# A change to a kernel

A Trainium2 kernel in raw Bass. Each change is traced through the code before it is run; then its result is given, and at the end why.

## The inputs

From the reference program:

~~~python
D_MODEL = 2048
BATCH = 1
SEQ = 256
DEPTH = 1
CHUNK = 64
MEM_LEN = 256
MIX = D_MODEL
EPS = 1e-6
NEG = -1e30
MLA_HEADS = 6
MLA_NOPE = 128
MLA_ROPE = 64
MLA_V = 128
MLA_Q_RANK = 512
MLA_KV_RANK = 256
ROPE_THETA = 10000.0
Q_BLOCK = 128
SSM_INNER = 768
SSM_HEAD_DIM = 64
SSM_HEADS = SSM_INNER // SSM_HEAD_DIM
SSM_GROUPS = 2
SSM_STATE = 128
SSM_CONV = 4
SSM_CONV_DIM = SSM_INNER + 2 * SSM_GROUPS * SSM_STATE
SWA_HEADS = 8
SWA_KV_HEADS = 2
SWA_HEAD_DIM = 64
SWA_WINDOW = 128
SWA_WINDOW_CHUNKS = SWA_WINDOW // CHUNK
X_HEADS = 4
X_HEAD_DIM = 128
D_FF = 5632
FFN_CONV = 3
MLA_COLS = MLA_Q_RANK + MLA_KV_RANK + MLA_ROPE
SSM_COLS = SSM_INNER + SSM_CONV_DIM + SSM_HEADS
SWA_COLS = (SWA_HEADS + 2 * SWA_KV_HEADS) * SWA_HEAD_DIM
IN_COLS = MLA_COLS + SSM_COLS + SWA_COLS
OUT_COLS = MLA_HEADS * MLA_V + SSM_INNER + SWA_HEADS * SWA_HEAD_DIM
kernel_name = "hybrid_mla_ssd_swa_stream_encoder"
~~~

The reference program's inputs, by name, type and shape:

~~~text
x: float32 [1, 256, 2048]
mem: float32 [1, 256, 2048]
positions: int32 [1, 256]
norm_mix: float32 [1, 2048]
w_in: float32 [1, 2048, 3660]
mla_q_norm: float32 [1, 512]
mla_w_uq: float32 [1, 512, 1152]
mla_kv_norm: float32 [1, 256]
mla_w_ukv: float32 [1, 256, 1536]
mla_out_norm: float32 [1, 768]
ssm_conv_w: float32 [1, 4, 1280]
ssm_conv_b: float32 [1, 1280]
ssm_dt_bias: float32 [1, 12]
ssm_a_log: float32 [1, 12]
ssm_d: float32 [1, 12]
ssm_norm: float32 [1, 768]
swa_sinks: float32 [1, 8]
swa_out_norm: float32 [1, 512]
w_out: float32 [1, 2048, 2048]
norm_cross: float32 [1, 2048]
norm_mem: float32 [1, 2048]
cross_wq: float32 [1, 2048, 512]
cross_wkv: float32 [1, 2048, 1024]
cross_wo: float32 [1, 512, 2048]
norm_ffn: float32 [1, 2048]
ffn_w_up: float32 [1, 2048, 11264]
ffn_conv_w: float32 [1, 3, 11264]
ffn_conv_b: float32 [1, 11264]
ffn_w_down: float32 [1, 5632, 2048]
norm_final: float32 [2048]
~~~

## The kernel

This version passes the check below. Parts that the changes do not touch are left out, as marked.

~~~python
from contextlib import ExitStack
import numpy as np
import concourse.bass as bass
from concourse import mybir
F32, F32R, I32 = mybir.dt.float32, mybir.dt.float32r, mybir.dt.int32
ALU, ACT, AX = mybir.AluOpType, mybir.ActivationFunctionType, mybir.AxisListType
P = 128
T = 256
TT = T // P
D = 2048
KD = D // P
M = 256
EPS = 1e-6
NEG = -1e30
FF = 5632
FT = FF // P
RING = 3
CH = 2048
MLA_H, NOPE, ROPE, VD = 6, 128, 64, 128
SSM_H, SSM_P = 12, 64
SWA_H, SWA_D = 8, 64
X_H, X_D = 4, 128
COL_KR, COL_Z, COL_XBC, COL_DT, COL_Q = 768, 832, 1600, 2880, 2892
N_XK, N_XV, N_CQ, N_KRDT, N_XBC, N_QKV, N_ZA, N_U, N_ZB, N_OUT, N_WQ, N_WO, N_FFN = 0, 4, 8, 14, 15, 25, 31, 34, 38, 41, 57, 61, 65
# ... lines 25 to 36 stand in the diff
def constant_table():
    c = np.zeros((P, C_ALL), np.float32)
    c[:, C_ID:C_ID + P] = np.eye(P)
    c[:, C_ONE:C_ONE + P] = 1.0
    q = np.arange(P)
    for base, window in ((C_MLA, 99), (C_SWA, 2)):
        for t, (lo, nk) in enumerate(((0, P), (P, T))):
# ... lines 44 to 56 left out
def products(n):
    extra = {N_U: 3, N_U + 1: 3, N_U + 2: 6, N_U + 3: 1}
    return n + 1 + sum(v for m, v in extra.items() if m <= n)
class Signal:
    def __init__(self, sem):
        self.sem, self.n = sem, 0
class Engine:
    def __init__(self, eng):
        self.eng, self.last = eng, None
    def mark(self, ins, signal):
        ins.then_inc(signal.sem, 1)
        signal.n = signal.n + 1
        self.last = signal
    def settle(self):
        self.eng.wait_ge(self.last.sem, self.last.n)
def encoder(nc, x, mem, positions, norm_mix, w_in, mla_q_norm, mla_w_uq, mla_kv_norm, mla_w_ukv, mla_out_norm,
            ssm_conv_w, ssm_conv_b, ssm_dt_bias, ssm_a_log, ssm_d, ssm_norm, swa_sinks, swa_out_norm, w_out,
            norm_cross, norm_mem, cross_wq, cross_wkv, cross_wo, norm_ffn, ffn_w_up, ffn_conv_w, ffn_conv_b,
            ffn_w_down, norm_final, table, out):
    ctx = ExitStack()
    with ctx:
        def sb(name, shape, dt=F32):
            return ctx.enter_context(nc.sbuf_tensor(name, shape, dt))
        signals = {}
        def S(name):
            if name not in signals:
                signals[name] = Signal(ctx.enter_context(nc.semaphore(name)))
            return signals[name]
# ... lines 85 to 87 left out
        uh = sb("uh", [P, KD, T], F32R)
        ul = sb("ul", [P, KD, T], F32R)
        ch = sb("ch", [P, 6, T], F32R)
        cl = sb("cl", [P, 6, T], F32R)
        tab = sb("tab", [P, C_ALL])
        vecs = sb("vecs", [P, V_ALL])
        small = sb("small", [P, 112])
        arena = sb("arena", [P, 20400])
        bank = [ctx.enter_context(nc.psum_tensor(f"bank{i}", [P, 512], F32)) for i in range(8)]
        ident, ones = tab[:, C_ID:C_ID + P], tab[:, C_ONE:C_ONE + P]
        def at(off, *shape):
            size = int(np.prod(shape))
            v = arena[:, off:off + size]
            if len(shape) == 2:
                v = v.rearrange("p (a b) -> p a b", b=shape[1])
            if len(shape) == 3:
                v = v.rearrange("p (a b c) -> p a b c", b=shape[1], c=shape[2])
            return v
        kxT = at(0, X_H, M)
        vx = at(1024, TT, 512)
        cosT, sinT = at(2048, T), at(2304, T)
# ... lines 109 to 120 left out
        v_tok = at(10496, TT, P)
# ... lines 122 to 125 left out
        x_tok = at(16128, TT, 768)
        cbm = at(17664, 2, 384)
        dec = at(18432, 4, 384)
        qn = at(13568, MLA_H, T)
        kn = at(15104, MLA_H, T)
        vm = at(16640, TT, MLA_H * VD)
        qr = at(18176, 3, T)
        rot = at(18944, T)
        sq_mla = at(13568, 6 * T)
        mems, xs, junk = at(2560, TT, D), at(6656, TT, D), at(10752, D)
# ... lines 136 to 142 stand in the diff
        q_x = at(4096, X_H, T)
        craw, cacc = at(10240, 4, T), at(11264, 4, T)
        sil, prod = at(12288, T), at(12544, T)
        gfin = at(13568, D)
        s_ss, s_var, s_std, s_r, s_t = 0, 2, 4, 6, 8
        s_dcol, s_sink, s_nsink = 10, 16, 24
# ... lines 149 to 154 stand in the diff
        block = ctx.enter_context(nc.Block())
        def tail(t):
            return {0: (0, P), 1: (P, T)}[t]
        @block.sync
        def _(sp):
            def raw_free(n):
                sp.wait_ge(S("lo_ready").sem, n - RING + 1)
            def load(n, src, shape, slot=None, off=0):
                slot = n % RING if slot is None else slot
                size = int(np.prod(shape))
                dst = raw[:, slot, off:off + size]
                if len(shape) == 2:
                    dst = dst.rearrange("p (a b) -> p a b", b=shape[1])
                    sp.dma_start(dst, src).then_inc(S(f"raw_landed{slot}").sem, 16)
                else:
                    dst = dst.rearrange("p (a b c) -> p a b c", b=shape[1], c=shape[2])
# ... lines 171 to 179 stand in the diff
                sp.dma_start(xs[:, t, :], x[0, t * P:(t + 1) * P, :]).then_inc(S("x_landed").sem, 16)
            sp.dma_start(posi.bitcast(I32), positions[0].partition_broadcast(P)).then_inc(S("pos_landed").sem, 16)
            sp.dma_start(small[:, s_dall:s_dall + SSM_H], ssm_d[0].partition_broadcast(P)).then_inc(S("params_landed").sem, 16)
            sp.dma_start(small[:, s_sink:s_sink + SWA_H], swa_sinks[0].partition_broadcast(P)).then_inc(S("params_landed").sem, 16)
            sp.dma_start(row12[:, 0:1], ssm_dt_bias.rearrange("l h -> h l")).then_inc(S("params_landed").sem, 16)
            sp.dma_start(row12[:, 1:2], ssm_a_log.rearrange("l h -> h l")).then_inc(S("params_landed").sem, 16)
            raw_free(3)
# ... lines 187 to 190 left out
            def load_columns(first, count, w, col):
                v = rows(w)
                with sp.Fori(0, count // RING) as i:
                    for s in range(RING):
                        n = first + s
                        sp.wait_ge(S("lo_ready").sem, i * RING + (n - RING + 1))
                        load(n, v[:, :, bass.ds(i * (RING * P) + (col + s * P), P)], (KD, P))
                for s in range(count // RING * RING, count):
                    raw_free(first + s)
                    load(first + s, v[:, :, col + s * P:col + (s + 1) * P], (KD, P))
            load_columns(N_CQ, 6, w_in, 0)
            raw_free(N_KRDT)
            slot = raw[:, N_KRDT % RING, :].rearrange("p (k c) -> p k c", c=P)
            for lo_, hi_, col in ((0, ROPE, COL_KR), (ROPE, ROPE + SSM_H, COL_DT)):
                sp.dma_start(slot[:, :, lo_:hi_], rows(w_in)[:, :, col:col + hi_ - lo_]).then_inc(
# ... lines 206 to 211 left out
            def load4(n, parts):
                raw_free(n)
                off = 0
                for src, k, h, e in parts:
                    dst = raw[:, n % RING, off:off + k * h * e].rearrange("p (k h e) -> p k h e", h=h, e=e)
                    for kt in range(k):
                        sp.dma_start(dst[:, kt], src[:, kt]).then_inc(S(f"raw_landed{n % RING}").sem, 16)
# ... lines 219 to 230 left out
            sp.wait_ge(S("out_done").sem, A_X)
            for t in range(TT):
                sp.dma_start(hres[:, t, :], x[0, t * P:(t + 1) * P, :]).then_inc(S("residual_landed").sem, 16)
# ... lines 234 to 239 left out
            sp.wait_ge(S("mix_added").sem, 8)
            sp.dma_start(gfin[:, :], norm_final.partition_broadcast(P)).then_inc(S("gfin_landed").sem, 16)
            with sp.Fori(0, GROUPS) as i:
                for c in range(GROUP):
                    n = N_FFN + c
                    sp.wait_ge(S("lo_ready").sem, i * GROUP + (n - RING + 1))
                    if c < 8:
                        col = (c % 2) * FF + (c // 2) * P
# ... lines 248 to 251 left out
            for cb in range(4):
                for t in range(TT):
                    sp.wait_ge(S(f"out_ready{t}").sem, cb + 1)
                    sp.dma_start(out[0, t * P:(t + 1) * P, cb * 512:(cb + 1) * 512],
                                 hwork[:, t, cb * 512:(cb + 1) * 512]).then_inc(S("out_stored").sem, 16)
            sp.wait_ge(S("out_stored").sem, 16 * TT * 4)
# ... lines 258 to 260 left out
        def _(act):
            a = Engine(act)
            def split(n, i=None, per=GROUP):
                act.wait_ge(S(f"raw_landed{n % RING}").sem, landed_at(n, i, per))
                if i is not None or n >= RING:
                    before = products(n - RING)
                    act.wait_ge(S("products_done").sem, before if i is None else i * per + before)
                a.mark(act.copy(hi[:, n % RING, :], raw[:, n % RING, :]), S("hi_ready"))
            def token_root(name):
                act.wait_ge(S(f"{name}_var").sem, 1)
                a.mark(act.activation(small[:, s_std:s_std + 2], small[:, s_var:s_var + 2], ACT.Sqrt), S(f"{name}_std"))
            def block_squares(name, added, base):
                for cb in range(4):
                    for t in range(TT):
                        act.wait_ge(S(added).sem, base + TT * cb + t + 1)
# ... lines 276 to 279 left out
                token_root(name)
            def token_hi(name, g, g_col, b):
                act.wait_ge(S(f"{name}_turned").sem, g + 1)
                for k in (2 * g, 2 * g + 1):
                    a.mark(act.activation(uh[:, k, :], bank[b][:, (k % 2) * T:(k % 2 + 1) * T], ACT.Copy,
                                          scale=vecs[:, g_col + k:g_col + k + 1]), S(f"{name}_hi"))
            def squares(name, src, sq, n):
                a.settle()
                a.mark(act.activation(sq[:, 0:n * T], src.rearrange("p a b -> p (a b)"), ACT.Square), S(f"{name}_sq"))
# ... lines 289 to 291 left out
            def feature_hi(name, src, n, dst_h, g_col):
                act.wait_ge(S(f"{name}_scaled").sem, 1)
                for k in range(n):
                    a.mark(act.activation(dst_h[:, k, :], src[:, k, :], ACT.Copy,
                                          scale=vecs[:, g_col + k:g_col + k + 1]), S(f"{name}_hi"))
            def attend_exp(j):
                act.wait_ge(S("negmax_ready").sem, j + 1)
                st = stat[:, j % 2, :]
                if j < A_MLA:
                    for t in range(TT):
                        act.activation(st[:, 4 + t:5 + t], small[:, s_sink + j:s_sink + j + 1], ACT.Exp, bias=st[:, t:t + 1])
                for t in range(TT):
# ... lines 304 to 307 left out
            def attend_turned(j):
# ... lines 309 to 312 left out
                a.mark(act.copy(pts[:, j % 2, 0:w], bank[5 + j % 2][:, 0:w]), S("probsT_copied"))
            def attend_out(pair):
                act.wait_ge(S("out_done").sem, 2 * pair + 2)
                if pair < A_MLA // 2:
                    ins = act.copy(o_swa[:, pair, :], bank[7][:, 0:T])
                elif pair < A_X // 2:
                    k = 2 * pair - A_MLA
                    ins = act.copy(o_mla[:, k:k + 2, :], bank[7][:, :].rearrange("p (a b) -> p a b", b=T))
                else:
                    k = 2 * pair - A_X
                    ins = act.copy(ch[:, k:k + 2, :], bank[7][:, :].rearrange("p (a b) -> p a b", b=T))
                a.mark(ins, S("out_copied"))
            def wait_product(n):
                act.wait_ge(S("products_done").sem, products(n))
# ... lines 327 to 336 stand in the diff
            act.dma_start(vrows[0:40, 1, :], ssm_conv_w[0].rearrange("k (r c) -> (k r) c", c=P)).then_inc(consts, 16)
# ... lines 338 to 365 stand in the diff
                        act.wait_ge(S("products_done").sem, products(n - 1))
                        token_hi("x", g, V_MIX, X_BANKS[g])
                split(n + 2)
            wait_product(N_XV + 3)
            for g in (6, 7):
                token_hi("x", g, V_MIX, X_BANKS[g])
            for n in range(N_CQ, N_CQ + 6):
                split(n + 2)
                take(n, n % 3, cq_raw[:, n - N_CQ, :])
            split(N_KRDT + 2)
            wait_product(N_KRDT)
            b = bank[N_KRDT % 3]
            a.mark(act.copy(krT[0:64, :], b[0:64, 0:T]), S("kr_parts"))
            a.mark(act.copy(krT[64:128, :], b[0:64, 0:T]), S("kr_parts"))
            a.mark(act.copy(dt_rows[0:SSM_H, 0, :], b[64:64 + SSM_H, 0:T]), S("tile_taken"))
            squares("cq", cq_raw[:, 0:4, :], sq_cq, 4)
            squares("ckv", cq_raw[:, 4:6, :], sq_ckv, 2)
            def conv_first(n):
# ... lines 384 to 387 left out
                a.mark(act.activation(convacc[:, n % RING, :], bank[n % 3][:, 0:T], ACT.Identity,
                                      scale=vecs[:, V_CW + 30 + c:V_CW + 31 + c], bias=vecs[:, V_CB + c:V_CB + c + 1]), S("conv_first"))
                a.mark(act.copy(convraw[:, n % RING, :], bank[n % 3][:, 0:T]), S("tile_taken"))
# ... lines 391 to 394 left out
            def take_x_tok(b):
                act.wait_ge(S("xbc_turned").sem, b + 1)
                for k in range(2):
                    a.mark(act.copy(x_tok[:, :, (2 * b + k) * P:(2 * b + k + 1) * P],
                                    bank[3 + b][:, k * T:(k + 1) * T].rearrange("p (t c) -> p t c", c=P)), S("x_tok_ready"))
            for n in range(N_XBC, N_XBC + 10):
                split(n + 2)
# ... lines 402 to 411 left out
                if n == 24:
                    feature_hi("cq", cq_raw, 4, ch, V_CQ)
# ... lines 414 to 443 left out
            def take_u(n):
# ... lines 445 to 448 left out
                for m, dst in enumerate(dsts):
                    act.wait_ge(S("products_done").sem, first + m + 1)
                    a.mark(act.copy(dst, bank[(first + m) % 3][:, 0:T]), S("tile_taken"))
# ... lines 452 to 508 left out
            def ffn_group(i, last=False):
# ... lines 510 to 514 left out
                for c in range(GROUP):
# ... lines 516 to 520 left out
                    if c < 8:
                        s, v, k = c % 4, c % 2, c // 2
                        act.wait_ge(S("products_done").sem, at_turn(products(n), GROUP))
# ... lines 524 to 540 left out
            for cb in range(4):
                c = slice(cb * 512, (cb + 1) * 512)
                a.mark(act.activation(hwork[:, 0, c], hwork[:, 0, c], ACT.Copy, scale=small[:, s_r:s_r + 1]), S("out_ready0"))
        @block.vector
        def _(dve):
            d = Engine(dve)
            step = S("vector_step")
            def go(ins, signal=None):
                d.mark(ins, signal or step)
                d.settle()
            def split(n, i=None, per=GROUP):
                v = n + 1
                dve.wait_ge(S("hi_ready").sem, v if i is None else i * per + v)
                if i is not None or n >= RING:
                    before = products(n - RING)
                    dve.wait_ge(S("products_done").sem, before if i is None else i * per + before)
                d.mark(dve.tensor_tensor(lo[:, n % RING, :], raw[:, n % RING, :], hi[:, n % RING, :].bitcast(F32), ALU.subtract),
                       S("lo_ready"))
            def newton(r, v, t, last=None):
                go(dve.tensor_tensor(t, r, r, ALU.mult))
                go(dve.tensor_tensor(t, t, v, ALU.mult))
                go(dve.tensor_scalar(t, t, -0.5, 1.5, ALU.mult, ALU.add))
                go(dve.tensor_tensor(r, r, t, ALU.mult), last)
            def token_rsqrt(name, last=None):
                v, sd = small[:, s_var:s_var + 2], small[:, s_std:s_std + 2]
                r, t_ = small[:, s_r:s_r + 2], small[:, s_t:s_t + 2]
                go(dve.tensor_scalar(v, small[:, s_ss:s_ss + 2], 1.0 / D, EPS, ALU.mult, ALU.add), S(f"{name}_var"))
                dve.wait_ge(S(f"{name}_std").sem, 1)
                go(dve.reciprocal(r, sd))
                newton(r, v, t_, last)
            def token_scale(name, src, dst):
                for q in range(4):
                    for t in range(TT):
                        c = slice(q * 512, (q + 1) * 512)
                        d.mark(dve.tensor_scalar(dst[:, t, c], src[:, t, c], small[:, s_r + t:s_r + t + 1], None, ALU.mult),
                               S(f"{name}_scaled"))
            def tile_squares(name, src):
                go(dve.tensor_tensor_reduce(junk_v, src[:, 1, :], src[:, 1, :], 1.0, 0.0, ALU.mult, ALU.add,
                                            small[:, s_ss + 1:s_ss + 2]))
                dve.wait_ge(S(f"{name}_ss").sem, 1)
# ... lines 581 to 586 stand in the diff
                    d.mark(dve.scalar_tensor_tensor(out=ul[:, k, :], in0=bank[b][:, (k % 2) * T:(k % 2 + 1) * T],
                                                    scalar=vecs[:, g_col + k:g_col + k + 1], in1=uh[:, k, :].bitcast(F32),
                                                    op0=ALU.mult, op1=ALU.subtract), S(f"{name}_lo"))
            def feature_var(name, b, tmp, dim):
                dve.wait_ge(S(f"{name}_ss").sem, 1)
                go(dve.tensor_scalar(tmp[:, 0, :], bank[b][:, 0:T], 1.0 / dim, EPS, ALU.mult, ALU.add), S(f"{name}_var"))
            def feature_scale(name, src, n, tmp):
# ... lines 594 to 596 left out
                go(dve.tensor_tensor(src, src, tmp[:, 1, :].unsqueeze(1).to_broadcast([P, n, T]), ALU.mult), S(f"{name}_scaled"))
            def feature_lo(name, src, n, dst_h, dst_l, g_col):
                dve.wait_ge(S(f"{name}_hi").sem, n)
                for k in range(n):
                    d.mark(dve.scalar_tensor_tensor(out=dst_l[:, k, :], in0=src[:, k, :], scalar=vecs[:, g_col + k:g_col + k + 1],
                                                    in1=dst_h[:, k, :].bitcast(F32), op0=ALU.mult, op1=ALU.subtract), S(f"{name}_lo"))
            def attend_mask(j):
# ... lines 604 to 608 left out
                if j < A_X:
                    col, scale = (C_SWA, SWA_D ** -0.5) if j < A_MLA else (C_MLA, (NOPE + ROPE) ** -0.5)
                    go(dve.scalar_tensor_tensor(out=s[:, 0:w], in0=b[:, 0:w], scalar=scale, in1=tab[:, col:col + w],
                                                op0=ALU.mult, op1=ALU.add), S("scores_taken"))
                else:
                    go(dve.tensor_scalar(s[:, 0:w], b[:, 0:w], X_D ** -0.5, None, ALU.mult), S("scores_taken"))
                for t in range(TT):
# ... lines 616 to 618 left out
                if j < A_MLA:
                    d.settle()
                    d.mark(dve.tensor_scalar(st[:, 0:2], st[:, 0:2], small[:, s_nsink + j:s_nsink + j + 1], None, ALU.min), S("negmax_ready"))
            def attend_norm(j):
                s, st = ssb[:, j % 2, :], stat[:, j % 2, :]
                dve.wait_ge(S("exp_done").sem, j + 1)
                if j < A_MLA:
                    go(dve.tensor_tensor(st[:, 2:4], st[:, 2:4], st[:, 4:6], ALU.add))
                go(dve.reciprocal(st[:, 6:8], st[:, 2:4]))
                for t in range(TT):
# ... lines 629 to 650 stand in the diff
            go(dve.tensor_scalar(kk, ang, float(1 / (2 * np.pi)), magic, ALU.mult, ALU.add))
            go(dve.tensor_scalar(kk, kk, -magic, None, ALU.add))
            go(dve.tensor_scalar(kl, kk, magic * 2.0 ** 12, None, ALU.add))
            go(dve.tensor_scalar(kl, kl, -magic * 2.0 ** 12, None, ALU.add))
            go(dve.tensor_tensor(kk, kk, kl, ALU.subtract))
            rest = 2 * np.pi
            for _ in range(4):
                e = 2.0 ** (np.floor(np.log2(rest)) - 10)
                part = float(np.floor(rest / e) * e)
                rest -= part
                go(dve.scalar_tensor_tensor(out=ang, in0=kl, scalar=-part, in1=ang, op0=ALU.mult, op1=ALU.add))
                go(dve.scalar_tensor_tensor(out=ang, in0=kk, scalar=-part, in1=ang, op0=ALU.mult, op1=ALU.add))
            lim = 3.1415925
            go(dve.tensor_scalar(kk, ang, lim, -lim, ALU.min, ALU.max), S("angles_ready"))
# ... lines 665 to 672 stand in the diff
                if n > N_XV:
                    for g in (2 * (n - N_XV) - 2, 2 * (n - N_XV) - 1):
                        dve.wait_ge(S("products_done").sem, products(n - 1))
                        token_lo("x", g, V_MIX, X_BANKS[g])
                split(n + 2)
            dve.wait_ge(S("products_done").sem, products(N_XV + 3))
# ... lines 679 to 685 stand in the diff
                go(dve.tensor_copy(small[rows_, s_dcol:s_dcol + 6],
                                   small[rows_, s_dall:s_dall + SSM_H].rearrange("p (t s) -> p t s", s=2)[:, :, half]))
            go(dve.tensor_scalar(small[:, s_nsink:s_nsink + SWA_H], small[:, s_sink:s_sink + SWA_H], -1.0, None, ALU.mult))
            for n in range(N_CQ, N_CQ + 6):
                split(n + 2)
            split(N_KRDT + 2)
            def conv_rest(n):
                c = n - N_XBC
                dve.wait_ge(S("tile_taken").sem, TAKEN_XBC + c + 1)
                s = n % RING
                for k in (1, 2, 3):
                    col = V_CW + 10 * (3 - k) + c
                    go(dve.scalar_tensor_tensor(out=convacc[:, s, k:T], in0=convraw[:, s, 0:T - k], scalar=vecs[:, col:col + 1],
                                                in1=convacc[:, s, k:T], op0=ALU.mult, op1=ALU.add),
# ... lines 700 to 702 left out
            for n in range(N_XBC, N_XBC + 10):
                split(n + 2)
                if n == 15:
                    dve.wait_ge(S("tile_taken").sem, TAKEN_XBC)
                    go(dve.tensor_scalar(r0, r0, row12[:, 0:1], None, ALU.add))
                    go(dve.tensor_scalar(r2, r0, -1.0, None, ALU.mult))
# ... lines 709 to 717 left out
                if n == 19:
                    dve.wait_ge(S("dt_ln").sem, 1)
                    go(dve.tensor_tensor(r3, r3, acum[H, :], ALU.add))
                    go(dve.tensor_tensor(r3, r3, r1, ALU.mult))
                    go(dve.tensor_tensor(r3, r3, r2, ALU.mult))
                    go(dve.tensor_tensor(r0, r0, r3, ALU.add))
                if n == 20:
                    dve.wait_ge(S("a_exp").sem, 1)
                    go(dve.tensor_scalar(r1, r0, row12[:, 2:3], -1.0, ALU.mult, ALU.mult))
                    for t in range(TT):
                        go(dve.tensor_tensor_scan(acum[H, t * P:(t + 1) * P], tab[H, C_ONE:C_ONE + P], r1[:, t * P:(t + 1) * P], 0.0,
                                                  ALU.mult, ALU.add))
                    go(dve.tensor_scalar(r2, acum[H, :], -1.0, None, ALU.mult))
# ... lines 731 to 777 left out
            def take_vm(t):
                dve.wait_ge(S("products_done").sem, products(N_U + 2) + t + 1)
                d.mark(dve.tensor_copy(vm[:, t, 0:512], bank[3][:, :]), S("vm_ready"))
                d.mark(dve.tensor_copy(vm[:, t, 512:768], bank[4][:, 0:256]), S("vm_ready"))
            for n in range(N_SSD, N_OUT + 1):
# ... lines 783 to 790 left out
                if n == N_U + 2:
                    rotate(krT)
                    for k in range(2):
                        dve.wait_ge(S("tile_taken").sem, TAKEN_U + 7 + k)
                        rotate(qr[:, k, :])
                if n == N_U + 3:
                    dve.wait_ge(S("tile_taken").sem, TAKEN_U + 9)
# ... lines 798 to 834 left out
            for cb in range(4):
                dve.wait_ge(S("products_done").sem, products(N_OUT + 12 + cb))
# ... lines 837 to 861 left out
            for n in range(N_WO, N_WO + 4):
                split(n + 2)
                dve.wait_ge(S("products_done").sem, products(n))
# ... lines 865 to 873 left out
            def ffn_group(i, last=False):
                def at_turn(v, per):
                    return i * per + v
                for c in range(GROUP):
# ... lines 878 to 882 left out
                    if c < 8:
                        s, v, k = c % 4, c % 2, c // 2
                        dve.wait_ge(S("fconv_raw").sem, at_turn(c + 3, 8))
                        for tap in (1, 2):
                            col = at_turn(v * FT + k + (V_FW + (2 - tap) * 2 * FT), 4)
# ... lines 888 to 895 left out
                    if c >= 9:
                        for cb in ((c - 9,) if c < 11 else (2, 3)):
                            dve.wait_ge(S("products_done").sem, at_turn(products(N_FFN + 8 + cb), GROUP))
# ... lines 899 to 921 left out
            for cb in range(4):
                c = slice(cb * 512, (cb + 1) * 512)
                d.mark(dve.tensor_scalar(hwork[:, 1, c], hwork[:, 1, c], small[:, s_r + 1:s_r + 2], None, ALU.mult), S("out_ready1"))
        @block.tensor
        def _(pe):
            done = S("products_done").sem
# ... lines 928 to 937 left out
            def tile_product(n, b, cols=P, mid=None, lo_signal=None):
                s = n % RING
                for k in range(KD):
                    if k == KD // 2 and mid:
                        mid()
                    if lo_signal and k % 2 == 0:
                        pe.wait_ge(S(lo_signal).sem, k + 2)
                    last = three(bank[b][0:cols, 0:T], hi[:, s, k * P:k * P + cols], lo[:, s, k * P:k * P + cols],
                                 uh[:, k, :], ul[:, k, :], k == 0, k == KD - 1)
                last.then_inc(done, 1)
            def row_product(n, xh, xl, k0, b0, start, stop, signal=True, ks=range(4), mid=None):
                s = n % RING
                for t in range(TT):
                    if t == 1 and mid:
                        mid()
                    for k in ks:
                        last = three(bank[b0 + t][:, :], hi[:, s, k * 512:(k + 1) * 512], lo[:, s, k * 512:(k + 1) * 512],
                                     xh[:, k0 + k, t * P:(t + 1) * P], xl[:, k0 + k, t * P:(t + 1) * P],
                                     start and k == ks[0], stop and k == ks[-1], stationary_x=True)
# ... lines 957 to 968 stand in the diff
                    last = pe.matmul(bank[b][:, 0:T], ones, sq[:, k * T:(k + 1) * T], start=(k == 0), stop=(k == n - 1))
                last.then_inc(S(f"{name}_ss").sem, 1)
            def scores(j):
                b = bank[3 + j % 2]
                if j >= 2:
                    pe.wait_ge(S("scores_taken").sem, j - 1)
# ... lines 975 to 982 left out
                else:
                    h = j - A_X
                    pairs = [(q_x[:, h, :], kxT[:, h, :])]
                for t in range(TT):
                    c0, c1 = span(j, t)
                    for m, (q, k) in enumerate(pairs):
                        last = pe.matmul(b[:, c0:c1], q[:, t * P:(t + 1) * P], k[:, 0:c1 - c0], start=(m == 0), stop=(m == len(pairs) - 1))
                last.then_inc(S("scores_done").sem, 1)
            def turn_probs(j):
# ... lines 992 to 995 left out
                for src, dst in blocks:
                    last = pe.transpose(bank[5 + j % 2][:, dst:dst + P], ssb[:, j % 2, src:src + P], ident)
                last.then_inc(S("probsT_done").sem, 1)
            def head_out(j):
# ... lines 1000 to 1008 left out
                for kt, q0, q1, c, start, stop in parts_:
                    if j < A_MLA:
                        r, g = 64 * (j % 2), j // 4
                        v, o = v_tok[:, kt, 64 * g:64 * g + 64], bank[7][r:r + 64, q0:q1]
                    else:
                        h = j - A_MLA if j < A_X else j - A_X
                        v, o = (vm if j < A_X else vx)[:, kt, h * P:(h + 1) * P], bank[7][:, T * (j % 2) + q0:T * (j % 2) + q1]
                    last = pe.matmul(o, v, pts[:, j % 2, c:c + q1 - q0], start=start, stop=stop)
                last.then_inc(S("out_done").sem, 1)
# ... lines 1018 to 1055 stand in the diff
                pe.wait_ge(S("tile_taken").sem, TAKEN_XBC + n - N_XBC - 2)
                tile_product(n, n % 3, mid=mid)
            def turn_x(b):
                pe.wait_ge(S("xbc_ready").sem, 2 * b + 2)
                for k in (2 * b, 2 * b + 1):
                    for t in range(TT):
                        o = (k % 2) * T + t * P
                        last = pe.transpose(bank[3 + b][:, o:o + P], xbcT[:, k, t * P:(t + 1) * P], ident)
                last.then_inc(S("xbc_turned").sem, 1)
            for n in range(N_XBC, N_QKV + 2):
# ... lines 1066 to 1068 left out
                if n == 22:
                    pe.wait_ge(S("dt_rows_ready").sem, 1)
                    pe.wait_ge(S("ckv_var").sem, 1)
                    for k, (row, t) in enumerate(((0, 0), (0, 1), (2, 0), (2, 1), (3, 0))):
                        last = pe.transpose(bank[6][:, 12 * k:12 * k + 12], dt_rows[0:SSM_H, row, t * P:(t + 1) * P],
                                            tab[0:SSM_H, C_ID:C_ID + SSM_H])
                    last.then_inc(S("dt_turned").sem, 1)
                if n in (22, 23, 24):
                    pe.wait_ge(S("vx_ready").sem, 2)
# ... lines 1078 to 1086 left out
            def spread(h):
# ... lines 1088 to 1091 left out
                pe.matmul(bank[3 + h % 2][:, 0:T], tab[0:SSM_H, C_ID + h:C_ID + h + 1].to_broadcast([SSM_H, P]), acum[0:SSM_H, :],
# ... lines 1093 to 1106 left out
            def latent_tile(index, w0, wcols, k0, kn_, s):
                pe.wait_ge(S("tile_taken").sem, TAKEN_U + index - 2)
                b = bank[(products(N_U - 1) + index) % 3]
                for k in range(kn_):
                    o = w0 + k * wcols
                    last = three(b[:, 0:T], hi[:, s, o:o + P], lo[:, s, o:o + P], ch[:, k0 + k, :], cl[:, k0 + k, :], k == 0, k == kn_ - 1)
                last.then_inc(done, 1)
            def latent_values(t, s):
                for b, c0, c1 in ((3, 0, 512), (4, 512, 768)):
                    for k in range(2):
                        o = k * MLA_H * VD
                        last = three(bank[b][:, 0:c1 - c0], hi[:, s, o + c0:o + c1], lo[:, s, o + c0:o + c1],
                                     ch[:, 4 + k, t * P:(t + 1) * P], cl[:, 4 + k, t * P:(t + 1) * P], k == 0, k == 1,
                                     stationary_x=True)
                last.then_inc(done, 1)
            for n in range(N_SSD, N_OUT):
# ... lines 1123 to 1128 left out
                if n == N_PAIR:
                    pe.wait_ge(S("tile_taken").sem, TAKEN_XBC + 16)
                    for t in range(TT):
                        last = pe.transpose(bank[7][:, t * P:(t + 1) * P], swa_v[:, t * P:(t + 1) * P], ident)
                    last.then_inc(S("v_turned").sem, 1)
# ... lines 1134 to 1155 left out
                elif n < N_U:
                    pe.wait_ge(S("tile_taken").sem, TAKEN_XBC + n - N_XBC - 2)
# ... lines 1158 to 1182 left out
                else:
                    pe.wait_ge(S("tile_taken").sem, TAKEN_U + 15 + (n - N_ZB) - 2)
# ... lines 1185 to 1196 left out
            for m, g in enumerate(OUT_ORDER):
# ... lines 1198 to 1200 left out
                for cb in range(4):
                    ready(n)
                    if n == N_OUT + 1:
                        pe.wait_ge(S("tile_taken").sem, TAKEN_U + 18)
# ... lines 1205 to 1209 left out
            for g in range(8):
                turn_group("hx", hwork, g, g)
            for n in range(N_WQ, N_WQ + 4):
# ... lines 1213 to 1215 left out
                if n == N_WQ + 3:
                    pe.wait_ge(S("tile_taken").sem, TAKEN_U + 19)
                    both(turn_probs, A_X // 2)
                def mid():
                    if n == N_WQ + 2:
                        pe.wait_ge(S("tile_taken").sem, TAKEN_U + 20)
# ... lines 1222 to 1224 left out
                tile_product(n, n % 3, mid=mid)
            pe.wait_ge(S("tile_taken").sem, TAKEN_U + 22)
# ... lines 1227 to 1240 left out
            for g in range(8):
                turn_group("hf", hwork, g, g)
            pe.wait_ge(S("hf_lo").sem, 16)
            with pe.Fori(0, GROUPS) as i:
                for c in range(8):
# ... lines 1246 to 1248 left out
                    tile_product(n, c % 2)
                for c in (8, 9):
                    pe.wait_ge(S("gated_lo").sem, i * 4 + 3)
                    ready(N_FFN + c, i, GROUP)
                    row_product(N_FFN + c, ch, cl, 0, FFN_BANKS[c - 8], True, False, signal=False, ks=range(3))
                pe.wait_ge(S("gated_lo").sem, i * 4 + 4)
                for c in (8, 9):
                    row_product(N_FFN + c, ch, cl, 0, FFN_BANKS[c - 8], False, True, ks=range(3, 4))
                for c in (10, 11):
                    ready(N_FFN + c, i, GROUP)
# ... lines 1259 to 1270 stand in the diff
def z_bank(n):
    return n % 3 if n < N_U else (n - N_ZB + 1) % 3
def pair_of(n):
    if N_PAIR <= n < N_PAIR + A_MLA // 2:
        return n - N_PAIR
    if N_ZB <= n < N_OUT:
# ... lines 1277 to 1285 left out
_INS = ['x', 'mem', 'positions', 'norm_mix', 'w_in', 'mla_q_norm', 'mla_w_uq', 'mla_kv_norm', 'mla_w_ukv',
        'mla_out_norm', 'ssm_conv_w', 'ssm_conv_b', 'ssm_dt_bias', 'ssm_a_log', 'ssm_d', 'ssm_norm', 'swa_sinks',
        'swa_out_norm', 'w_out', 'norm_cross', 'norm_mem', 'cross_wq', 'cross_wkv', 'cross_wo', 'norm_ffn',
# ... lines 1289 to 1306 left out
~~~

## The check

Each version is built for the chip and then run in the instruction-level simulator with its race detector on. The run must end, and the outputs must be finite and agree with the reference within bounds. A version can fail by a data race, a semaphore race, a deadlock, NaN or inf, wrong values, a read of memory that it has not written, or a refusal by the build. The simulator fills memory that was never written with NaN and refuses most reads of bytes that still belong to an earlier tile. The race detector takes semaphore waits and drains, with what follows from them, as order. Queue order serves between TensorE's matmuls and transposes, except in the row-tile case below; on another engine it does not order a compute instruction's write after an earlier compute instruction's read, whatever the distance. It also counts as data races, when nothing orders them, two engines on one PSUM bank and 32-partition quadrant, reads included; two matmuls from different row tiles of one tiling mode into one bank and quadrant; and two Pool instructions in which different Q7 cores both read or both write the same 16 partitions, the cores being counted from each operand's start partition. A wait on an engine's compute instruction covers its earlier compute instructions. Most reads of SBUF or PSUM bytes last written under another tensor's name are refused, padding included.

## Change 1, to the kernel above

~~~diff
--- before.py
+++ after.py
@@ -25,12 +25,13 @@
 GROUP = 12
 GROUPS = FT // 4
 LAST = N_FFN + GROUP * GROUPS
-V_MIX, V_CROSS, V_MEM, V_FFN, V_CQ, V_CKV, V_MLA, V_SSM, V_SWA, V_CB = 0, 16, 32, 48, 64, 68, 70, 76, 82, 86
-V_ROWS_A = 96
+V_MIX, V_CROSS, V_FFN, V_CQ, V_CKV, V_MLA, V_SSM, V_SWA, V_CB = 0, 16, 32, 48, 52, 54, 60, 66, 70
+V_ROWS_A = 80
 V_CW = V_ROWS_A
 V_FW = V_CW + 40
 V_FB = V_FW + 3 * 2 * FT
-V_ALL = V_FB + 2 * FT
+V_MEM = V_FB + 2 * FT
+V_ALL = V_MEM + 16
 C_ID, C_ONE, C_MLA, C_SWA, C_CAUSAL, C_INV, C_SGN = 0, 128, 256, 640, 1024, 1408, 1409
 C_ALL = 1410
 A_SWA, A_MLA, A_X = 0, SWA_H, SWA_H + MLA_H
@@ -136,7 +137,10 @@
         vrows = at(12800, 6, P)
         posi = at(13568, T)
         ang, kk, kl, tmp4 = at(13824, T), at(14080, T), at(14336, T), at(14592, T)
+        mem_rows = at(14848, P)
         junk_v = at(15104, D)
+        mem_diag, x_diag = at(17152, TT, P), at(17408, TT, P)
+        mem_scale = at(17664, T)
         hres = at(2048 + 14000, TT, D)
         hwork = at(6144, TT, D)
         hjunk = at(2048, 4, 512)
@@ -149,6 +153,7 @@
         s_cols = 32
         s_dall = 96
         stat = sb("stat", [P, 2, 8])
+        mem_r = sb("mem_r", [P, TT])
         parts = sb("parts", [P, TT, 4])
         row12 = sb("row12", [SSM_H, 4])
         assert arena.shape[1] >= 18176 + 768 + 256
@@ -171,9 +176,12 @@
                     sp.dma_start(dst, src).then_inc(S(f"raw_landed{slot}").sem, 16)
             def rows(w):
                 return w[0].rearrange("(k p) c -> p k c", p=P)
-            for t in range(TT):
-                sp.dma_start(mems[:, t, :], mem[0, t * P:(t + 1) * P, :]).then_inc(S("mem_landed").sem, 16)
+            for q in range(4):
+                sp.dma_start(mems[:, :, q * 512:(q + 1) * 512],
+                             mem[0].rearrange("(t p) d -> p t d", p=P)[:, :, q * 512:(q + 1) * 512]).then_inc(S(f"mem_landed{q}").sem, 16)
             load(0, rows(cross_wkv)[:, :, 0:P], (KD, P))
+            for q in range(4):
+                sp.wait_ge(S(f"mem_landed{q}").sem, 16)
             load(1, rows(cross_wkv)[:, :, P:2 * P], (KD, P))
             load(2, rows(cross_wkv)[:, :, 2 * P:3 * P], (KD, P))
             for t in range(TT):
@@ -327,10 +335,20 @@
             def take(n, b, dst):
                 wait_product(n)
                 a.mark(act.copy(dst, bank[b][:, 0:T]), S("tile_taken"))
-            consts = S("consts_landed").sem
-            act.dma_start(tab[:, :], table[:, :]).then_inc(consts, 16)
+            act.dma_start(tab[:, 0:2 * P], table[:, 0:2 * P]).then_inc(S("consts_landed").sem, 16)
+            act.dma_start(mem_rows[0:16, :], norm_mem.rearrange("l (r c) -> (l r) c", c=P)).then_inc(S("consts_landed").sem, 16)
+            act.wait_ge(S("vecs_turned").sem, 1)
+            a.mark(act.copy(vecs[:, V_MEM:V_ALL], bank[7][:, V_MEM:V_ALL]), S("vecs_ready"))
+            a.settle()
+            for g in range(4):
+                token_hi("mem", g, V_MEM, g)
+            split(0)
+            for g in range(4, 8):
+                token_hi("mem", g, V_MEM, g)
+            consts = S("vectors_landed").sem
+            act.dma_start(tab[:, 2 * P:], table[:, 2 * P:]).then_inc(consts, 16)
             at_row = 0
-            for v, n in ((norm_mix, 16), (norm_cross, 16), (norm_mem, 16), (norm_ffn, 16), (mla_q_norm, 4),
+            for v, n in ((norm_mix, 16), (norm_cross, 16), (norm_ffn, 16), (mla_q_norm, 4),
                          (mla_kv_norm, 2), (mla_out_norm, 6), (ssm_norm, 6), (swa_out_norm, 4), (ssm_conv_b, 10)):
                 act.dma_start(vrows[at_row:at_row + n, 0, :], v.rearrange("l (r c) -> (l r) c", c=P)).then_inc(consts, 16)
                 at_row += n
@@ -338,28 +356,22 @@
             for k in range(3):
                 act.dma_start(vrows[0:2 * FT, 2 + k, :], ffn_conv_w[0, k].rearrange("(r c) -> r c", c=P)).then_inc(consts, 16)
             act.dma_start(vrows[0:2 * FT, 5, :], ffn_conv_b[0].rearrange("(r c) -> r c", c=P)).then_inc(consts, 16)
-            act.wait_ge(S("mem_landed").sem, 32)
             a.mark(act.activation(junk, mems[:, 0, :], ACT.Square, accum_out=small[:, s_ss:s_ss + 1]), S("mem_ss"))
+            split(1)
             token_root("mem")
-            split(0)
-            act.wait_ge(S("vecs_turned").sem, 1)
-            a.mark(act.copy(vecs[:, :], bank[7][:, 0:V_ALL]), S("vecs_ready"))
+            split(2)
+            act.wait_ge(S("vecs_turned").sem, 2)
+            a.mark(act.copy(vecs[:, 0:V_MEM], bank[3][:, 0:V_MEM]), S("vecs_ready"))
             a.settle()
-            for g in range(8):
-                token_hi("mem", g, V_MEM, MEM_BANKS[g])
-                if g == 3:
-                    split(1)
+            split(3)
             act.wait_ge(S("x_landed").sem, 32)
             a.mark(act.activation(junk, xs[:, 0, :], ACT.Square, accum_out=small[:, s_ss:s_ss + 1]), S("x_ss"))
-            for n in range(N_XK, N_XK + 4):
-                split(n + 2)
-                take(n, n % 3, kxT[:, n, :])
-                if n == N_XK:
-                    token_root("x")
-                if n == N_XK + 2:
-                    for f in range(2):
-                        act.wait_ge(S("angles_ready").sem, f + 1)
-                        a.mark(act.activation((sinT, cosT)[f], (kk, kl)[f], ACT.Sin), S("sincos"))
+            split(4)
+            token_root("x")
+            for f in range(2):
+                act.wait_ge(S("angles_ready").sem, f + 1)
+                a.mark(act.activation((sinT, cosT)[f], (kk, kl)[f], ACT.Sin), S("sincos"))
+            split(5)
             for n in range(N_XV, N_XV + 4):
                 if n > N_XV:
                     for g in (2 * (n - N_XV) - 2, 2 * (n - N_XV) - 1):
@@ -581,6 +593,9 @@
             def sum_parts(name):
                 dve.wait_ge(S(f"{name}_parts").sem, 8)
                 go(dve.tensor_reduce(small[:, s_ss:s_ss + 2], parts[:, :, :], AX.X, ALU.add))
+            def diagonal(name, diag):
+                for t in range(TT):
+                    d.mark(dve.tensor_scalar(diag[:, t, :], ident, small[:, s_r + t:s_r + t + 1], None, ALU.mult), S(f"{name}_diagonal"))
             def token_lo(name, g, g_col, b):
                 dve.wait_ge(S(f"{name}_hi").sem, 2 * g + 2)
                 for k in (2 * g, 2 * g + 1):
@@ -629,22 +644,34 @@
                     c0, c1 = span(j, t)
                     ins = dve.tensor_scalar(s[:, c0:c1], s[:, c0:c1], st[:, 6 + t:7 + t], None, ALU.mult)
                     d.mark(ins, S("probs_ready") if t == 1 else step)
-            dve.wait_ge(S("mem_landed").sem, 32)
+            dve.wait_ge(S("vecs_ready").sem, 1)
+            for g in range(4):
+                token_lo("mem", g, V_MEM, g)
+            split(0)
+            for g in range(4, 8):
+                token_lo("mem", g, V_MEM, g)
             tile_squares("mem", mems)
+            split(1)
             token_rsqrt("mem")
-            token_scale("mem", mems, mems)
-            split(0)
-            dve.wait_ge(S("vecs_ready").sem, 1)
-            for g in range(8):
-                token_lo("mem", g, V_MEM, MEM_BANKS[g])
-            split(1)
+            diagonal("mem", mem_diag)
+            split(2)
+            for t in range(TT):
+                go(dve.tensor_copy(mem_r[:, t:t + 1], small[:, s_r + t:s_r + t + 1]))
+            dve.wait_ge(S("mem_spread").sem, 1)
+            go(dve.tensor_copy(mem_scale, bank[4][:, 0:T]))
+            def take_key(n):
+                dve.wait_ge(S("products_done").sem, products(n))
+                d.mark(dve.tensor_tensor(kxT[:, n, :], bank[n % 3][:, 0:T], mem_scale, ALU.mult), S("key_taken"))
             dve.wait_ge(S("x_landed").sem, 32)
             tile_squares("x", xs)
-            split(2)
+            take_key(0)
+            split(3)
             token_rsqrt("x")
-            token_scale("x", xs, xs)
+            diagonal("x", x_diag)
+            take_key(1)
+            split(4)
             dve.wait_ge(S("pos_landed").sem, 16)
-            dve.wait_ge(S("consts_landed").sem, N_CONSTS)
+            dve.wait_ge(S("vectors_landed").sem, N_VECTORS)
             go(dve.tensor_copy(ang, posi.bitcast(I32)))
             go(dve.tensor_scalar(ang, ang, tab[:, C_INV:C_INV + 1], None, ALU.mult))
             magic = 1.5 * 2.0 ** 23
@@ -665,8 +692,9 @@
             go(dve.tensor_scalar(tmp4, ang, float(np.pi / 2), float(-2 * np.pi), ALU.is_gt, ALU.mult))
             go(dve.scalar_tensor_tensor(out=kl, in0=ang, scalar=float(np.pi / 2), in1=tmp4, op0=ALU.add, op1=ALU.add))
             go(dve.tensor_scalar(kl, kl, lim, -lim, ALU.min, ALU.max), S("angles_ready"))
-            for n in range(N_XK + 1, N_XK + 4):
-                split(n + 2)
+            split(5)
+            take_key(2)
+            take_key(3)
             dve.wait_ge(S("sincos").sem, 1)
             go(dve.tensor_scalar(sinT, sinT, tab[:, C_SGN:C_SGN + 1], None, ALU.mult))
             for n in range(N_XV, N_XV + 4):
@@ -679,7 +707,7 @@
             for g in (6, 7):
                 token_lo("x", g, V_MIX, X_BANKS[g])
             for t in range(TT):
-                d.mark(dve.tensor_copy(vx[:, t, :], bank[4 + t][:, :]), S("vx_ready"))
+                d.mark(dve.tensor_scalar(vx[:, t, :], bank[4 + t][:, :], mem_r[:, t:t + 1], None, ALU.mult), S("vx_ready"))
             dve.wait_ge(S("params_landed").sem, 16 * 4)
             for half in range(2):
                 rows_ = slice(64 * half, 64 * half + 64)
@@ -957,12 +985,25 @@
                 if signal:
                     last.then_inc(done, 1)
             def turn_group(name, src, g, b):
-                pe.wait_ge(S(f"{name}_scaled").sem, TT * (g // 2) + TT)
+                if name != "mem":
+                    pe.wait_ge(S(f"{name}_scaled").sem, TT * (g // 2) + TT)
                 for k in (2 * g, 2 * g + 1):
                     for t in range(TT):
                         o = (k % 2) * T + t * P
                         last = pe.transpose(bank[b][:, o:o + P], src[:, t, k * P:(k + 1) * P], ident)
                 last.then_inc(S(f"{name}_turned").sem, 1)
+            def turn_scaled(name, src, diag, g, b):
+                pe.wait_ge(S(f"{name}_diagonal").sem, TT)
+                for k in (2 * g, 2 * g + 1):
+                    for t in range(TT):
+                        o = (k % 2) * T + t * P
+                        last = pe.matmul(bank[b][:, o:o + P], src[:, t, k * P:(k + 1) * P], diag[:, t, :], start=True, stop=True)
+                last.then_inc(S(f"{name}_turned").sem, 1)
+            def spread_scale(name, diag, b):
+                pe.wait_ge(S(f"{name}_diagonal").sem, TT)
+                for t in range(TT):
+                    last = pe.matmul(bank[b][:, t * P:(t + 1) * P], ones, diag[:, t, :], start=True, stop=True)
+                last.then_inc(S(f"{name}_spread").sem, 1)
             def square_sum(name, sq, n, b):
                 pe.wait_ge(S(f"{name}_sq").sem, 1)
                 for k in range(n):
@@ -1018,38 +1059,45 @@
             def both(f, pair):
                 f(2 * pair)
                 f(2 * pair + 1)
-            pe.wait_ge(S("consts_landed").sem, N_CONSTS)
-            for k, (r, col) in enumerate(((96, 0), (40, V_CW), (88, V_FW), (88, V_FW + 88), (88, V_FW + 176), (88, V_FB))):
-                last = pe.transpose(bank[7][:, col:col + r], vrows[0:r, k, :], tab[0:r, C_ID:C_ID + r])
-            last.then_inc(S("vecs_turned").sem, 1)
+            pe.wait_ge(S("consts_landed").sem, 32)
+            pe.transpose(bank[7][:, V_MEM:V_ALL], mem_rows[0:16, :], tab[0:16, C_ID:C_ID + 16]).then_inc(S("vecs_turned").sem, 1)
             for g in range(8):
+                pe.wait_ge(S(f"mem_landed{g // 2}").sem, 16)
                 if g == 7:
-                    pe.wait_ge(S("mem_lo").sem, 2)
-                turn_group("mem", mems, g, MEM_BANKS[g])
-            pe.wait_ge(S("mem_lo").sem, 16)
+                    pe.wait_ge(S("vecs_ready").sem, 1)
+                turn_group("mem", mems, g, g)
             for n in range(N_XK, N_XK + 4):
                 ready(n)
-                if n >= 3:
-                    pe.wait_ge(S("tile_taken").sem, n - 2)
-                tile_product(n, n % 3)
+                if n == 3:
+                    pe.wait_ge(S("key_taken").sem, 1)
+                tile_product(n, n % 3, lo_signal="mem_lo" if n == 0 else None)
+                if n == 0:
+                    pe.wait_ge(S("vectors_landed").sem, N_VECTORS)
+                    for k, (r, col) in enumerate(((V_ROWS_A, 0), (40, V_CW), (88, V_FW), (88, V_FW + 88), (88, V_FW + 176), (88, V_FB))):
+                        last = pe.transpose(bank[3][:, col:col + r], vrows[0:r, k, :], tab[0:r, C_ID:C_ID + r])
+                    last.then_inc(S("vecs_turned").sem, 1)
+                if n == 1:
+                    spread_scale("mem", mem_diag, 4)
             for n in range(N_XV, N_XV + 4):
                 ready(n)
                 g = n - N_XV
                 row_product(n, uh, ul, 4 * g, 4, g == 0, g == 3)
                 if g == 0:
-                    pe.wait_ge(S("tile_taken").sem, 4)
+                    pe.wait_ge(S("key_taken").sem, 4)
+                    pe.wait_ge(S("vecs_ready").sem, 2)
                 if g == 3:
                     pe.wait_ge(S("x_lo").sem, 4)
                 for gg in (2 * g, 2 * g + 1):
-                    turn_group("x", xs, gg, X_BANKS[gg])
+                    turn_scaled("x", xs, x_diag, gg, X_BANKS[gg])
             with_lo = "x_lo"
             for n in range(N_CQ, N_CQ + 6):
                 ready(n)
-                pe.wait_ge(S("tile_taken").sem, n - N_CQ + 2)
+                if n >= N_CQ + 3:
+                    pe.wait_ge(S("tile_taken").sem, n - N_CQ - 2)
                 tile_product(n, n % 3, lo_signal=with_lo)
                 with_lo = None
             ready(N_KRDT)
-            pe.wait_ge(S("tile_taken").sem, 8)
+            pe.wait_ge(S("tile_taken").sem, 4)
             tile_product(N_KRDT, N_KRDT % 3, ROPE + SSM_H)
             def w_in_tile(n, mid=None):
                 ready(n)
@@ -1259,12 +1307,11 @@
                     if c == 11:
                         pe.wait_ge(S("ffn_added").sem, i * 8 + 2)
                     row_product(N_FFN + c, ch, cl, 0, FFN_BANKS[c - 8], True, True)
-MEM_BANKS = (0, 1, 2, 3, 4, 5, 6, 0)
 X_BANKS = (0, 1, 2, 3, 6, 7, 0, 1)
 FFN_BANKS = (2, 4, 6, 2)
 OUT_ORDER = (3, 0, 1, 2)
-N_CONSTS = 16 * (1 + 10 + 1 + 3 + 1)
-TAKEN_XBC = 11
+N_VECTORS = 16 * (1 + 9 + 1 + 3 + 1)
+TAKEN_XBC = 7
 TAKEN_U = TAKEN_XBC + 16 + 3
 N_SSD = 27
 N_PAIR = 33
~~~

### Trace

1. The hunks, in order.
- Constants: V_MEM moves to the end of vecs. V_ROWS_A=80, V_CW=80, V_FW=120, V_FB=120+264=384, V_MEM=472, V_ALL=488.
- Arena: adds mem_rows, mem_diag, x_diag and mem_scale. A new tensor mem_r is added.
- sync: mems arrives in four column quarters on mem_landed0..3; all four are awaited before load(1).
- scalar: table and vector loads split over consts_landed and vectors_landed; two vecs copies; the splits reordered; key copies removed.
- vector: diagonal(), mem_r, mem_scale, take_key; token_scale dropped for mem and x; vx scaled.
- tensor: turn_scaled and spread_scale; vecs transposes use banks 7 and 3; new key_taken waits; tile_taken counts lowered.
- Tail: N_VECTORS=240, TAKEN_XBC=7, MEM_BANKS removed.

2. Indices of vecs. The rows written to vrows number 16+16+16+4+2+6+6+4+10=80, matching V_ROWS_A and the offsets 0, 16, 32, 48, 52, 54, 60, 66, 70. The vectors_landed DMAs are tab, 9 vectors, conv_w, 3 taps and a bias: 15×16=240. consts_landed gets two DMAs, and PE waits for 32, their full total. Column 488 fits a 512-column bank.

3. Arena. tmp4 ends at 14848, mem_rows takes 14848..14976, junk_v 15104..17152, mem_diag 17152..17408, x_diag 17408..17664, mem_scale 17664..17920. The printed early buffers (kxT, vx, cos/sin, mems, xs, junk to 12800, vrows to 13568, posi onward) are disjoint from these. x_tok and cbm overlap them but come later: x_tok follows xbc_turned, a PE signal after the last diagonal read, and take_key(3) precedes key_taken 4, which PE awaits. Some views are left out.

4. Space. Taking the omitted lines 85 to 87 as raw, hi and lo at 24576 bytes each: 73728+32768+12288+5640+1952+448+81600+64+32+16 = 208536, and mem_r adds 8, giving 208544. The Trainium skill gives about 208 KiB usable, 212992 bytes. It fits.

5. First vecs piece. PE waits `consts_landed` 32 and transposes into bank 7, columns 472:488. Scalar waits vecs_turned 1, copies, and signals vecs_ready 1. Could g=7 overwrite bank 7 early? `if g == 7: pe.wait_ge(S("vecs_ready").sem, 1)` prevents it.

6. Mem turn. Group g covers columns 256g..256g+256; quarter g//2 holds them, and PE waits on it. Group 0 reads quarter 0, group 4 quarter 2, group 7 quarter 3. Scalar's Square of mems[:, 0, :] lost its `mem_landed` wait, as did tile_squares. Scalar has passed mem_turned 8, behind which PE waited all four quarters; vector's mem_hi 16 follows from that. Both reads are ordered.

7. First key product. token_lo waits mem_hi 2g+2, so scalar has finished both halves of a bank before vector reads it. PE's k=0 waits mem_lo 2 (bank 0 fully read) and k=14 waits mem_lo 16. Banks 1 to 7 are therefore free after product 0, including bank 3 for the vector transposes and bank 4 for the spread. ready(0)'s body is left out; split(0) follows groups 0..3 without any wait on PE's product, so no cycle appears.

8. Second vecs piece. PE fills bank 3, columns 0:472, after vectors_landed 240. Scalar copies at vecs_turned 2 into vecs[:, 0:V_MEM], disjoint from the columns vector reads for mem. Bank 3 is next written by turn_scaled gg=3; PE has passed vecs_ready 2 at g == 0. The settle after the copy covers scalar's later V_MIX reads.

9. Statistics. Scalar's x Square overwrites small[:, 0:1]. Had vector read the mem sum? token_root("mem") earlier waited mem_var, signalled after that read. x's s_r overwrites mem's after the diagonal and mem_r reads; each intervening `go` settles them. The ident read follows vecs_ready, hence consts_landed. junk's two writes are separated by `a.settle()` after the second vecs copy.

10. Arithmetic. The spread gives out[m, n] = Σ ones[k, m]·diag[k, n] = r_n on every partition, and kxT has tokens on its free axis. vx has tokens on partitions and uses mem_r. turn_scaled gives src.T @ diag, the scaled transpose. Each of its four matmuls starts its own columns; clearing the bank's written-bits loses nothing because none of them accumulates. take_key has one PSUM input and one SBUF input, which is allowed.

11. Does mem_scale's read of bank 4 race with row_product(4)? Key product 3 waits key_taken 1, and vector's `go(dve.tensor_copy(mem_scale, bank[4]...))` settled before take_key(0). PE is therefore ordered behind the copy. Bank 0 for n=3 is released by that same wait.

12. Progress by hand. Vector waits mem_ss, then hi_ready 2 for split(1); scalar issues split(1) before token_root. Vector's mem_var releases scalar's root, and split(2) follows. mem_spread needs products 0 and 1 and the diagonal, all already available. Scalar split(3) needs product 0. Scalar split(4) needs product 1 and raw tile 4, which SP loads once lo_ready is 2; token_root("x") then meets x_var. Vector emits both angles before its split(5), and scalar needs them before its own. Scalar split(5) needs product 2, which needs only split(2). Product 3 needs key_taken 1; keys 2 and 3 then follow and give key_taken 4. No cycle arises.

13. x turn and later counts. Banks 0 and 1 are reused at g=3 after x_lo 4. For n=8, bank 2 held x group 2, while lo_signal's first wait is only x_lo 2. Is that enough? Between split(7) and split(8) vector runs token_lo 2 and 3, so ready(8), if it is the lo_ready 9 wait its use implies, covers the bank. Its body is omitted, but its role in gating lo forces that order. n=9 and 10 follow x_lo 16; n=11 waits tile_taken 1 and so reuses bank 2 after take(8). n=14 waits 4, covering n=11's bank 2. n=15 waits 7−2=5, covering n=12's bank 0. Six takes plus dt_rows make 7, as TAKEN_XBC states.

14. uh reuse. x group g overwrites k 2g, 2g+1 only after products(n-1); for n=5 that frees k=0..3, exactly groups 0 and 1. For n=7, product 6 is done and groups 4 and 5 own k=8..11.

15. No fault follows from the printed lines. The riskiest new access is the reuse of bank 4 after the scale spread, closed by `pe.wait_ge(S("key_taken").sem, 1)`. Next is mems read without its own landing wait, closed by the mem_turned chain. The forecast is that the version passes.

Verdict before the run: it passes the check (chance of passing: 87 in 100).

### Result

The version passed the check.

## Why change 1 passed

A near version failed with a semaphore race:

~~~text
SemaphoreRace: PE (I-3082) waits for semaphore $100 mem_landed >= 16, which can be met by SP (I-52) (incremented it to 16) and also by SP (I-55) (incremented it to 64): on hardware the wait may pass after either.
~~~

From that version to this one:

~~~diff
--- before.py
+++ after.py
@@ -179,7 +179,8 @@
             for q in range(4):
                 sp.dma_start(mems[:, :, q * 512:(q + 1) * 512],
-                             mem[0].rearrange("(t p) d -> p t d", p=P)[:, :, q * 512:(q + 1) * 512]).then_inc(S("mem_landed").sem, 16)
+                             mem[0].rearrange("(t p) d -> p t d", p=P)[:, :, q * 512:(q + 1) * 512]).then_inc(S(f"mem_landed{q}").sem, 16)
             load(0, rows(cross_wkv)[:, :, 0:P], (KD, P))
-            sp.wait_ge(S("mem_landed").sem, 64)
+            for q in range(4):
+                sp.wait_ge(S(f"mem_landed{q}").sem, 16)
             load(1, rows(cross_wkv)[:, :, P:2 * P], (KD, P))
             load(2, rows(cross_wkv)[:, :, 2 * P:3 * P], (KD, P))
@@ -1062,5 +1063,5 @@
             pe.transpose(bank[7][:, V_MEM:V_ALL], mem_rows[0:16, :], tab[0:16, C_ID:C_ID + 16]).then_inc(S("vecs_turned").sem, 1)
             for g in range(8):
-                pe.wait_ge(S("mem_landed").sem, 16 * (g // 2 + 1))
+                pe.wait_ge(S(f"mem_landed{g // 2}").sem, 16)
                 if g == 7:
                     pe.wait_ge(S("vecs_ready").sem, 1)
~~~

The easiest place to break was the split of the mem load into four column quarters, which PE starts consuming before all have landed. SP issues the four DMAs with no wait between them. Each raises its own semaphore, `.then_inc(S(f"mem_landed{q}").sem, 16)`, and PE waits for exactly the quarter it reads: `pe.wait_ge(S(f"mem_landed{g // 2}").sem, 16)`. Sixteen on that semaphore can come only from that quarter's DMA.

The near version differs only there. All four DMAs raised one `mem_landed`, and PE waited for `16 * (g // 2 + 1)`. The message reports PE (I-3082) waiting for 16, which SP (I-52), bringing it to 16, or SP (I-55), bringing it to 64, can meet. These are likely the first and fourth quarter loads.

The rule, from the message: a wait must not be one that can also be met by an increment it did not count and that is ordered neither after the wait nor after the increments it counted. The Trainium skill's page on DMA gives the hardware reason: a DMA's engines finish independently, completion is not FIFO, and DMAs in flight sharing a semaphore can fill each other's count, seen there as stale partitions.

The removed full-load waits are also replaced: scalar reaches its Square of `mems` after mem_turned 8, vector after mem_hi 16, and both follow PE's four quarter waits.

The trace in hindsight. The forecast was right. Step 6 decided it: it matched each group to its quarter and wait, and derived the order of the later reads of `mems`. It did not say why one shared count would fail, and step 15 ranked bank 4 as the riskiest access, so the real risk was only half argued.

Step 12 is false in "product 2, which needs only split(2)": PE reaches product 2 only after `spread_scale("mem", mem_diag, 4)`, which waits for mem_diagonal 2. Vector marks the diagonal before its split(2), so no cycle follows.

Steps 7 and 13 rested on the left-out body of `ready`, step 4 on the left-out raw, hi and lo allocations, and step 3 on left-out views. The pass settles these doubts for the simulator; a chip was not run.

To carry over. When one load is split into several DMAs in flight and a consumer starts on the first pieces, check that each piece has its own semaphore, since a partial count on a shared one does not say which piece landed.
